# A change to a kernel

A Trainium2 kernel in Tile. Each change is traced through the code before it is run; then its result is given, and at the end why.

## The inputs

From the reference program:

~~~python
D_MODEL = 1024
BATCH = 1
SEQ = 128
DEPTH = 2
DEC_BATCH = 1
DEC_SEQ = 512
PAST_LEN = 128
GRID_W = 64
N_EVEN = (DEPTH + 1) // 2
N_ODD = DEPTH // 2
N_SUB = 3
HEAD_DIM = 64
N_RET = 8
RET_DK = 64
RET_DV = 64
RET_CHUNK = 128
RET_GN_EPS = 1e-5
N_Q = 8
N_KV = 2
Q_GROUP = N_Q // N_KV
Q_BLOCK = 128
ROPE_THETA = 10000.0
N_NA = 16
NA_KR_MAX = 8
NA_KC = 16
D_FF = 2816
EPS = 1e-6
RET_W = N_RET * RET_DK
RET_VW = N_RET * RET_DV
GQA_W = N_Q * HEAD_DIM
KV_W = N_KV * HEAD_DIM
AB_IN = 2 * RET_W + 2 * RET_VW + GQA_W + 2 * KV_W
AB_SPLITS = (RET_W, 2 * RET_W, 2 * RET_W + RET_VW, 2 * RET_W + 2 * RET_VW,
             2 * RET_W + 2 * RET_VW + GQA_W, 2 * RET_W + 2 * RET_VW + GQA_W + KV_W)
AB_OUT = RET_VW + GQA_W
NA_W = N_NA * HEAD_DIM
kernel_name = 'hybrid_flow_retention_gqa_natten'
_drawn_inputs = setup_inputs
def setup_inputs(seed: int = 0) -> dict:
    key = jax.random.key(seed)
    ks = jax.random.split(key, 26)
    def nrm(i, shape, scale):
        return jax.random.normal(ks[i], shape, jnp.float32) * scale
    D = D_MODEL
    decay_logit = jnp.log(2.0 ** (5.0 + jnp.arange(N_RET, dtype=jnp.float32)) - 1.0)
    return {
        'x_prompt': nrm(0, (BATCH, SEQ, D), 1.0),
        'x_sample': nrm(1, (DEC_BATCH, DEC_SEQ, D), 1.0),
        'cache_gqa_k': nrm(2, (DEC_BATCH, N_EVEN, PAST_LEN, N_KV, HEAD_DIM), 1.0),
        'cache_gqa_v': nrm(3, (DEC_BATCH, N_EVEN, PAST_LEN, N_KV, HEAD_DIM), 1.0),
        'state_ret_fwd': nrm(4, (DEC_BATCH, N_EVEN, N_RET, RET_DK, RET_DV), 0.5),
        'state_ret_bwd': nrm(5, (DEC_BATCH, N_EVEN, N_RET, RET_DK, RET_DV), 0.5),
        'cache_na_k': nrm(6, (DEC_BATCH, N_ODD, PAST_LEN, N_NA, HEAD_DIM), 1.0),
        'cache_na_v': nrm(7, (DEC_BATCH, N_ODD, PAST_LEN, N_NA, HEAD_DIM), 1.0),
        'c': nrm(8, (DEC_BATCH, D), 1.0),
        'c_ctx': nrm(9, (D,), 1.0),
        'mod_w': nrm(10, (DEPTH, D, 3 * N_SUB * D), 0.5 * D ** -0.5),
        'mod_b': nrm(11, (DEPTH, 3 * N_SUB * D), 0.02),
        'norm_pre': 1.0 + nrm(12, (DEPTH, N_SUB, D), 0.02),
        'norm_post': 1.0 + nrm(13, (DEPTH, N_SUB, D), 0.02),
        'ffn_w_in': nrm(14, (DEPTH, 2, D, 2 * D_FF), D ** -0.5),
        'ffn_w_out': nrm(15, (DEPTH, 2, D_FF, D), D_FF ** -0.5),
        'ab_w_in': nrm(16, (N_EVEN, D, AB_IN), D ** -0.5),
        'ab_w_out': nrm(17, (N_EVEN, AB_OUT, D), AB_OUT ** -0.5),
        'ret_decay_fwd': decay_logit[None, :] + nrm(18, (N_EVEN, N_RET), 0.1),
        'ret_decay_bwd': decay_logit[None, :] + nrm(19, (N_EVEN, N_RET), 0.1),
        'ret_gn': 1.0 + nrm(20, (N_EVEN, RET_VW), 0.02),
        'gqa_q_norm': 1.0 + nrm(21, (N_EVEN, HEAD_DIM), 0.02),
        'gqa_k_norm': 1.0 + nrm(22, (N_EVEN, HEAD_DIM), 0.02),
        'na_w_qkv': nrm(23, (N_ODD, D, 3 * NA_W), D ** -0.5),
        'na_w_out': nrm(24, (N_ODD, NA_W, D), NA_W ** -0.5),
        'na_rpb': nrm(25, (N_ODD, N_NA, 2 * NA_KR_MAX - 1, 2 * NA_KC - 1), 0.1),
    }
def setup_inputs(seed=0):
    import zlib
    import numpy as np
    out = dict(_drawn_inputs(seed))
    spreads = {}
    factors = {'cache_gqa_k': 5.477,
     'cache_gqa_v': 4.189,
     'norm_post': 5.704,
     'ret_gn': 8.0,
     'gqa_q_norm': 8.0,
     'gqa_k_norm': 3.494,
     'na_rpb': 5.276}
    for name, (base, spread) in spreads.items():
        noise = np.random.default_rng([zlib.crc32(name.encode()), seed]).standard_normal(out[name].shape)
        drawn = base * np.exp(spread * noise) if base else spread * noise
        out[name] = __import__('jax').numpy.asarray(drawn.astype(out[name].dtype))
    for name, factor in factors.items():
        out[name] = (out[name] * factor).astype(out[name].dtype)
    return out
~~~

## The kernel

This version passes the check below. Parts that the changes do not touch are left out, as marked.

~~~python
import itertools
from contextlib import ExitStack
import concourse.bass as bass
import concourse.tile as tile
from concourse import mybir
from concourse._compat import with_exitstack
F32 = mybir.dt.float32
F32R = mybir.dt.float32r
BF16 = mybir.dt.bfloat16
AF = mybir.ActivationFunctionType
ALU = mybir.AluOpType
AX = mybir.AxisListType
D = 1024
NK = D // 128
NT = 5
TOK = NT * 128
SAMPLE, PROMPT = 0, 1
D_FF = 2816
N_FF = D_FF // 128
PARTS = (2, 4, 4, 4, 4, 4)
EPS = 1e-6
W_BUFS = 5
# ... lines 23 to 28 stand in the diff
        self.nc, self.raw_pool, self.w_pool, self.specs = nc, raw_pool, w_pool, specs
        self.raws, self.ready = [], []
        self.n_dma = self.n_split = self.n_get = self.n_done = 0
        self.late, self.extra = late, {}
        self.limit = W_BUFS
    def load(self):
        if self.n_dma == len(self.specs):
            return
        k, n, srcs = self.specs[self.n_dma][1]
        raw = self.raw_pool.tile([128, 1024], F32, tag="raw", name="raw", bufs=RAW_BUFS)
        view = raw[:, :k * n].rearrange("p (k n) -> p k n", k=k)
        for p0, np_, c0, src in srcs:
            self.nc.sync.dma_start(out=view[p0:p0 + np_, :, c0:c0 + src.shape[-1]], in_=src)
        self.raws.append(raw)
        self.n_dma += 1
    def _room(self):
# ... lines 45 to 47 left out
        if key in self.late:
            return key in self.extra
        held = [k for k, _ in self.specs[self.n_done:self.n_split] if k not in self.late]
        return len(held) < self.limit
    def pump(self):
        while self.n_dma < min(len(self.specs), self.n_split + RAW_BUFS):
            self.load()
        while self._room():
            self.split()
            self.load()
    def split(self):
        key, (k, n, _) = self.specs[self.n_split]
        raw = self.raws.pop(0)
        if key in self.late:
            hi, lo = self.extra.pop(key)()
        else:
            hi = self.w_pool.tile([128, 1024], F32R, tag="whi", name="whi", bufs=W_BUFS)
            lo = self.w_pool.tile([128, 1024], F32R, tag="wlo", name="wlo", bufs=W_BUFS)
        self.nc.scalar.copy(hi[:, :k * n], raw[:, :k * n])
        self.nc.vector.tensor_tensor(
            out=lo[:, :k * n], in0=raw[:, :k * n], in1=hi[:, :k * n].bitcast(F32), op=ALU.subtract
        )
        self.ready.append(
            (hi[:, :k * n].rearrange("p (k n) -> p k n", k=k), lo[:, :k * n].rearrange("p (k n) -> p k n", k=k))
        )
        self.n_split += 1
    def get(self, key):
        assert self.specs[self.n_get][0] == key, (self.specs[self.n_get][0], key)
        self.n_get += 1
        return self.ready.pop(0)
# ... lines 78 to 80 left out
PASSES = ((0, 0), (0, 1), (1, 0))
GROUPS = ((0, 384), (384, 256))
def whole(src):
    return src.shape[1], src.shape[2], [(0, 128, 0, src)]
def kblock(w, k0, nk, c0, n):
    return w[k0 * 128:(k0 + nk) * 128, c0:c0 + n].rearrange("(k p) n -> p k n", p=128)
def merge(a, b, idle=None):
    ta, tb = sum(c for c, _ in a), sum(c for c, _ in b)
    qa, qb = [g for _, g in a], [g for _, g in b]
    da = db = 0.0
    while qa or qb:
        use_a = qa and (not qb or da * tb <= db * ta)
        q = qa if use_a else qb
        cost = next(q[0], None)
        if idle and not qa:
            idle()
        if cost is None:
            q.pop(0)
        elif use_a:
            da += cost
        else:
            db += cost
@with_exitstack
def hybrid_flow_kernel(ctx: ExitStack, tc: tile.TileContext, I, O, subs=None):
    nc = tc.nc
    subs = subs or [(l, s) for l in range(2) for s in range(3)]
    const = ctx.enter_context(tc.tile_pool(name="const", bufs=1))
    state = ctx.enter_context(tc.tile_pool(name="state", bufs=1))
    dram = ctx.enter_context(tc.tile_pool(name="dram", bufs=1, space=bass.MemoryType.DRAM))
    wpool = ctx.enter_context(tc.tile_pool(name="w", bufs=1))
    tokp = ctx.enter_context(tc.tile_pool(name="tok", bufs=2))
    small = ctx.enter_context(tc.tile_pool(name="small", bufs=4))
    cur = {}
    def bank(shape=(128, 512), dtype=F32):
        return cur["ps"].tile(list(shape), dtype, tag="ps", name="ps")
    def psum_pool():
        return tc.tile_pool(name="psum", bufs=8, space=bass.MemoryType.PSUM, reuse_waits="tile")
    def big(tag, shape, dtype=F32):
        return tokp.tile(list(shape), dtype, tag=tag, name=tag)
    specs = []
    def ffn_parts():
        f0, out = 0, []
        for n in PARTS:
            out.append(list(range(f0, f0 + n)))
            f0 += n
        return out
    late = set()
    def ffn_specs(l, j):
        wi, wo = I["ffn_w_in"][l, j], I["ffn_w_out"][l, j]
        first = not specs
        if first:
            for q in range(NK // 2):
                srcs = [(0, 128, 256 * u, kblock(wi, 2 * q, 2, u * D_FF, 256)) for u in range(2)]
                specs.append((("first", q), (2, 512, srcs)))
        for p, fts in enumerate(ffn_parts()):
            for f in fts if p or not first else ():
                for u in range(2):
                    specs.append((("in", l, j, f, u), whole(kblock(wi, 0, 8, u * D_FF + f * 128, 128))))
            if p < len(PARTS) - 1:
                for h in range(2):
                    for f in fts[::2]:
                        specs.append((("out", l, j, f, h), whole(kblock(wo, f, 2, h * 512, 512))))
            else:
                for f in fts:
                    specs.append((("out", l, j, f), whole(kblock(wo, f, 1, 0, 1024))))
                late.update(("out", l, j, f) for f in fts[-2:])
    AB_COLS = {"q": 0, "k": 512, "v": 1024, "g": 1536}
    def ab_specs():
        w, wo = I["ab_w_in"][0], I["ab_w_out"][0]
        for j in range(5):
            if j < 4:
                for n in "qkvg":
                    specs.append((("ab", n, j), whole(kblock(w, 0, 8, AB_COLS[n] + 128 * j, 128))))
            if j > 0:
                for n in GQA_BESIDE[j - 1]:
                    c0 = {"k": 2560, "v": 2688}.get(n)
                    specs.append((("gqa", n), whole(kblock(w, 0, 8, 2048 + 128 * n if c0 is None else c0, 128))))
        for k in (0, 2):
            for h in range(2):
                specs.append((("mo", 0, k, h), whole(kblock(wo, k, 2, h * 512, 512))))
        for j in (0, 2):
            for h in range(2):
                srcs = []
                for g in range(2):
                    r0 = 512 + 256 * g + 64 * j
                    src = wo[r0:r0 + 128, h * 512:(h + 1) * 512].rearrange("(k p) n -> p k n", p=64)
                    srcs.append((64 * g, 64, 0, src))
                specs.append((("mo", 0, 4 + j, h), (2, 512, srcs)))
        late.update(("mo", 0, k, h) for k, h in OUT_LATE)
    def na_specs():
        w, wo = I["na_w_qkv"][0], I["na_w_out"][0]
        for j in range(8):
            for n in range(3):
                specs.append((("na", n, j), whole(kblock(w, 0, 8, 1024 * n + 128 * j, 128))))
        for k in range(0, NK, 2):
            for h in range(2):
                specs.append((("mo", 1, k, h), whole(kblock(wo, k, 2, h * 512, 512))))
        late.update(("mo", 1, k, h) for k, h in OUT_LATE)
# ... lines 179 to 183 left out
    ident = const.tile([128, 128], F32, name="ident")
# ... lines 185 to 199 left out
    hT = [state.tile([128, NK, TOK], F32R, name=f"hT{i}") for i in range(2)]
    modrows = [[dram.tile([2, D], F32, name=f"mod{l}_{r}") for r in range(9)] for l in range(2)]
    nc.scalar.activation(out=cc, in_=craw, func=AF.Silu)
    def split(src, hi, lo):
        a = nc.scalar.copy(hi, src)
        return a, nc.vector.tensor_tensor(out=lo, in0=src, in1=hi.bitcast(F32), op=ALU.subtract)
# ... lines 206 to 210 left out
    def mod_gen(pool, todo):
        N, NQ = 512, 4
        units = [(l, r, h, q) for l, r in todo for h in range(D // N) for q in range(NQ)]
        raws, late = {}, []
        def load(i):
            if i < len(units):
                l, r, h, q = units[i]
                raw = pool.tile([128, 2, N], F32, tag="mraw", name="mraw", bufs=2)
# ... lines 219 to 221 left out
        for i, (l, r, h, q) in enumerate(units):
            load(i + 1)
            raw = raws.pop(i)
# ... lines 225 to 238 left out
            if q == NQ - 1:
                row = pool.tile([128, 256], F32, tag="mrow1", name="mrow1", bufs=2)
                c0 = r * D + h * N
# ... lines 242 to 248 left out
                def reduce(acc=acc, l=l, r=r, h=h, row=row):
# ... lines 250 to 258 left out
                    for c in range(2):
                        dst = modrows[l][r][c, h * N:(h + 1) * N].rearrange("(e n) -> e n", e=2)
# ... lines 261 to 295 left out
        for m, (src, c0, n) in zip(ms, pieces):
# ... lines 297 to 305 left out
    def post_norm(t, pieces, G, last=False):
        yg = big("tok", [128, D])
        r = rstd(pieces)
        for i, (src, c0, n) in enumerate(pieces):
            eng = nc.vector if src.space == bass.MemoryType.PSUM or (last and i) else nc.gpsimd
            eng.tensor_tensor(out=yg[:, c0:c0 + n], in0=src, in1=G[cond_of(t)][:, c0:c0 + n], op=ALU.mult)
        for c0, n in [(c0, n) for _, c0, n in pieces] if last else [(0, D)]:
# ... lines 313 to 321 left out
        ps = [bank([128, 4, 128]) for _ in range(2)]
# ... lines 323 to 338 left out
    def tail(emit, pieces, G, nxt, m, mid=None):
# ... lines 340 to 348 left out
        def turn(t):
            if nxt is not None:
                return to_feature(t, xn[t], m)
# ... lines 352 to 366 left out
    def finish(t):
        dst = O["y_sample"][0, t * 128:(t + 1) * 128, :] if t < 4 else O["y_prompt"][0]
# ... lines 369 to 391 left out
    def ffn(fp, l, s, pending, side, nxt, banks0=None):
# ... lines 393 to 395 left out
        G = m = None
# ... lines 397 to 412 left out
        for p, fts in enumerate(parts):
# ... lines 414 to 459 left out
            if p == 2:
                G = load_gate(l, s, 0.5)
# ... lines 462 to 472 left out
            if not last:
                for h in range(2):
                    ws = [stream.get(("out", l, j, f, h)) for f in fts[::2]]
                    for tiles in ((0, 1, 2), (3, 4)):
# ... lines 477 to 483 left out
                        for t in tiles:
                            dst = yacc[t][:, h * 512:(h + 1) * 512]
# ... lines 486 to 489 left out
            else:
# ... lines 491 to 504 left out
                def emit(t):
                    acc = [bank() for _ in range(2)]
                    cols = [slice(h * 512, (h + 1) * 512) for h in range(2)]
# ... lines 508 to 517 left out
                    for h in range(2):
                        dst = yacc[t][:, cols[h]]
# ... lines 520 to 525 left out
    def start(sp, l, s):
# ... lines 527 to 534 left out
        def load(ct):
            for kk in range(2):
                raw = raws[ct, kk] = sp.tile([128, 4, 2, 128], F32, tag="raw", name="raw", bufs=8)
# ... lines 538 to 553 left out
        for t in range(NT):
            xn = pre_norm(t)
            for half in range(2):
                ps = bank([128, 4, 128])
                for k in range(4):
                    c0 = (4 * half + k) * 128
# ... lines 560 to 659 left out
    def evac(banks, dst, scale=None):
# ... lines 661 to 665 left out
    def evac_f32(banks, dst, func=AF.Copy):
        for grp, (o, n) in enumerate(GROUPS):
            nc.scalar.activation(out=dst[:, o:o + n], in_=banks[grp], func=func)
    def mixer_ab(mp, mctx, pending, nxt):
        rctx, gctx = ExitStack(), ExitStack()
        rp = rctx.enter_context(tc.tile_pool(name="ret", bufs=1, reuse_waits="tile"))
        xctx = ExitStack()
        xp = xctx.enter_context(tc.tile_pool(name="retx", bufs=1, side="right", reuse_waits="tile"))
        def mt(shape=(128, TOK), dtype=F32):
            return mp.tile(list(shape), dtype, tag="m", name="m", bufs=10)
        def rt(shape=(128, TOK), dtype=F32):
            return rp.tile(list(shape), dtype, tag="r", name="r", bufs=6)
        def wt(tag, shape, dtype=F32):
            return wpool.tile(list(shape), dtype, tag=tag, name=tag, bufs=W_BUFS)
# ... lines 680 to 715 left out
        jobs, after = [], []
# ... lines 717 to 725 left out
        def project(j, banks=None):
            out = {}
            def steps():
                bs = banks
                for half, names in enumerate(("qk", "vg")):
# ... lines 731 to 736 left out
                    if half == 0:
# ... lines 738 to 740 left out
                        kp = out["kp"] = rp.tile([128, 128], F32, tag="kp", name="kp", bufs=2)
# ... lines 742 to 759 left out
        def retain(j, pr):
            def scores(hh, jt):
                qk, r = pr["qk"], slice(64 * hh, 64 * hh + 64)
                ps = bank()
                for n, (a, b) in enumerate(PASSES):
                    nc.tensor.matmul(
                        out=ps, lhsT=qk[r, 2 + a, jt * 128:(jt + 1) * 128], rhs=qk[r, b, 0:512],
                        start=(n == 0), stop=(n == 2),
                    )
                st = wt("wlo", [128, 512])
                nc.vector.tensor_tensor(
                    out=st, in0=ps, in1=tab[hh][:, 384 - 128 * jt:896 - 128 * jt], op=ALU.mult
                )
                S = wt("whi", [128, 2, 512], F32R)
                split(st, S[:, 0, :], S[:, 1, :])
                return S
# ... lines 776 to 801 left out
            def steps():
# ... lines 803 to 806 left out
                v2 = big("tok", [128, NT, 2, 128], F32R)
                pa, pb = bank([128, 4, 128]), bank([128, 1, 128])
# ... lines 809 to 819 left out
                items = [(hh, jt) for hh in range(2) for jt in range(4)]
# ... lines 821 to 833 left out
                nc.tensor.transpose(pk, pr["kp"], ident)
# ... lines 835 to 895 left out
        def group_norm(j, o, gate):
# ... lines 897 to 911 left out
            def back():
                pa, pb = spare_bank([128, 4, 128]), spare_bank([128, 128])
# ... lines 914 to 924 left out
        def token_major(gT):
            pa, pb = bank([128, 4, 128]), bank([128, 128])
# ... lines 927 to 929 left out
        def heads_in(n, gT):
# ... lines 931 to 934 left out
            def turn():
                pa, pb = token_major(gT)
                nc.scalar.copy(gt[:, 0:4].rearrange("p t h d -> p (t h d)"), pa)
                nc.scalar.copy(gt[:, 4].rearrange("p h d -> p (h d)"), pb)
# ... lines 939 to 952 left out
            def rope():
                t2 = tmp[:, 1, 0:512].rearrange("p (t h d) -> p t h d", t=4, h=2)
                for hh in range(2):
                    src = gt[:, 0:4, hh, :].rearrange("p t (a b e) -> p t a b e", a=2, b=2)
                    dst = t2[:, :, hh, :].rearrange("p t (a b e) -> p t a b e", a=2, b=2)
# ... lines 958 to 964 left out
            return [turn, norm, wait, scale, rope]
        def values_in(vT):
            def load():
                nc.sync.dma_start(out=v[:, 5, :], in_=I["cache_gqa_v"][0, 0].rearrange("s h d -> s (h d)"))
            def turn():
                pa, pb = token_major(vT)
                nc.scalar.copy(v[:, 0:4, :], pa)
                nc.scalar.copy(v[:, 4, :], pb)
                nc.sync.dma_start(out=O["new_gqa_v"][0, 0].rearrange("s h d -> s (h d)"), in_=v[:, 4, :])
            return [load, turn]
        def keys_in(gt):
            cache = mt([128, 1, 2, 64])
# ... lines 977 to 991 left out
            def turn(key, part, h, last):
                blk = st[key, part].rearrange("p b u d -> p b (u d)")
                n = blk.shape[1] // 2
                for i in range(0, n, 4):
                    m = min(4, n - i)
                    ps = bank([128, 4, 128], F32R)
                    for t in range(m):
                        nc.tensor.transpose(ps[:, t, :], blk[:, 2 * (i + t) + h, :], ident_r)
                    src = ps[:, 0:m, :].rearrange("p t d -> p (t d)").bitcast(F32)
                    if key == "c":
                        dst = kT2[:, part, h, 512:640]
                    elif i == 4:
                        dst = kPT[:, part, h, :]
                    else:
                        dst = kT2[:, part, h, 0:512]
                    if h:
                        nc.vector.tensor_copy(dst, src)
                    else:
                        nc.scalar.copy(dst, src)
                if last:
                    st.pop((key, part))
# ... lines 1013 to 1021 left out
        def queries_in(j):
# ... lines 1023 to 1027 left out
            def turn(hh):
                if hh == 0 and j % 2 == 0:
                    for i in range(2):
                        qT[2 * j + i] = mt(dtype=F32R)
                ps = spare_bank([128, 4, 128], F32R)
                for t in range(4):
                    nc.tensor.transpose(ps[:, t, :], stk[:, t, hh, :], ident_r)
                dst, src = qT[2 * j + hh][:, 0:512], ps.rearrange("p t d -> p (t d)").bitcast(F32)
                if hh:
                    nc.vector.tensor_copy(dst, src)
                else:
                    nc.scalar.copy(dst, src)
# ... lines 1040 to 1066 left out
        pr, gen = project(0, banks)
# ... lines 1068 to 1074 left out
        for j in range(4):
# ... lines 1076 to 1084 left out
            if j < 3:
                nx, gen = project(j + 1)
                beside.insert(0, (26100, gen))
            merge(beside, [(22000, retain(j, pr))], job)
            pr = nx
# ... lines 1090 to 1092 left out
        gp = gctx.enter_context(tc.tile_pool(name="gqa", bufs=1, reuse_waits="tile"))
# ... lines 1094 to 1101 left out
        with tc.tile_pool(name="psa", bufs=2, space=bass.MemoryType.PSUM, reuse_waits="tile") as pp:
            def pt_bank(shape=(128, 4, 128), dtype=F32):
                return pp.tile(list(shape), dtype, tag="pt", name="pt", bufs=3)
            spare_bank = pt_bank
            ptag = [0]
            def pt_tile():
                ptag[0] ^= 1
                return big(("tok", "xn")[ptag[0]], [128, 512])
            def scores(h, t, total):
                ps = pp.tile([128, 2, 512], F32, tag="sc", name="sc", bufs=2)
                q = qT[h][:, t * 128:(t + 1) * 128]
                for c in range(2):
                    for p in range(2):
                        nc.tensor.matmul(
                            out=ps[:, c, 0:320], lhsT=q, rhs=kT2[:, p, h // 4, c * 320:(c + 1) * 320],
                            start=(p == 0), stop=(p == 1),
                        )
                nb = small.tile([128, 1], F32, tag="nb", name="nb")
                nc.vector.tensor_reduce(out=nb, in_=ps[:, :, 0:320], axis=AX.XY, op=ALU.max)
                nc.vector.tensor_scalar(out=nb, in0=nb, scalar1=-0.125, scalar2=None, op0=ALU.mult)
                n = next(count) % 10
                P = gp.tile([128, 2, 320], F32, tag="P", name="P", bufs=6) if n < 6 else mt([128, 2, 320])
                nc.scalar.activation(out=P, in_=ps[:, :, 0:320], func=AF.Exp, scale=0.125, bias=nb, accum_out=total)
                return P.rearrange("p a b -> p (a b)")
            def turn(Ps, kt):
                ps = pt_bank()
                for i in range(4):
                    nc.tensor.transpose(ps[:, i, :], Ps[i][:, kt * 128:(kt + 1) * 128], ident)
                PT = pt_tile()
                if kt % 2:
                    nc.scalar.copy(PT, ps.rearrange("p i q -> p (i q)"))
                else:
                    nc.vector.tensor_copy(PT, ps.rearrange("p i q -> p (i q)"))
                return PT
            def weigh(acc, PT, kt):
                for g in range(2):
                    nc.tensor.matmul(
                        out=acc[64 * g:64 * g + 64, :], lhsT=v[:, kt if kt < 4 else 5, 64 * g:64 * g + 64],
                        rhs=PT[:, 256 * g:256 * g + 256], start=(kt == 0), stop=(kt == 4),
                    )
            def prompt():
                Ps = []
                for g in range(2):
                    ps = pp.tile([128, 4, 128], F32, tag="sc", name="sc", bufs=2)
# ... lines 1146 to 1153 left out
                    P = mt([128, 4, 128])
                    nc.vector.tensor_reduce(out=nb, in_=ps, axis=AX.X, op=ALU.max)
                    nc.vector.tensor_scalar(out=nb, in0=nb, scalar1=-0.125, scalar2=None, op0=ALU.mult)
                    for i in range(4):
                        nc.scalar.activation(
                            out=P[:, i, :], in_=ps[:, i, :], func=AF.Exp, scale=0.125, bias=nb[:, i], accum_out=sm[:, i]
                        )
                    nc.vector.reciprocal(out=sm, in_=sm)
                    nc.vector.tensor_tensor(out=P, in0=P, in1=sm.to_broadcast([128, 4, 128]), op=ALU.mult)
                    Ps.append(P)
                yield
                PT = []
                for g in range(2):
                    ps = pt_bank()
                    for i in range(4):
                        nc.tensor.transpose(ps[:, i, :], Ps[g][:, i, :], ident)
                    PT.append(pt_tile())
                    (nc.vector.tensor_copy if g else nc.scalar.copy)(PT[g], ps.rearrange("p i q -> p (i q)"))
                yield
                acc = pp.tile([128, 512], F32, tag="av", name="av", bufs=1)
                for g in range(2):
                    nc.tensor.matmul(
                        out=acc[64 * g:64 * g + 64, :], lhsT=v[:, 4, 64 * g:64 * g + 64], rhs=PT[g],
# ... lines 1177 to 1179 left out
                split(acc, hT[0][:, 4:8, 512:640], hT[1][:, 4:8, 512:640])
                yield
            units = [(h, q) for h in range(4) for q in range(2)]
            items = [(h + 4 * g, 2 * q + i) for h, q in units for g in range(2) for i in range(2)]
            side, Ps, sums, count = prompt(), [], {}, itertools.count()
            def more():
                n = len(Ps)
                if n < len(items):
                    if n % 4 == 0:
                        sums[n // 4] = small.tile([128, 4, 1], F32, tag="sums", name="sums", bufs=3)
                    Ps.append(scores(*items[n], sums[n // 4][:, n % 4]))
            for _ in range(4 + AHEAD):
                more()
            for n, (h, q) in enumerate(units):
                sm = sums.pop(n)
                nc.vector.reciprocal(out=sm, in_=sm)
                diag = wt("wlo", [128, 4, 128])
                nc.gpsimd.tensor_tensor(
                    out=diag, in0=ident.unsqueeze(1).to_broadcast([128, 4, 128]), in1=sm.to_broadcast([128, 4, 128]),
                    op=ALU.mult,
                )
                acc = pp.tile([128, 2, 256], F32, tag="av", name="av", bufs=1)
# ... lines 1202 to 1206 left out
                for kt in range(5):
                    PT = turn(Ps[4 * n:4 * n + 4], kt)
                    if kt:
                        weigh(acc[:, 0], late, kt - 1)
# ... lines 1211 to 1213 left out
                    late = PT
                weigh(acc[:, 0], late, 4)
                rs = wt("whi", [128, 2, 256])
                nc.scalar.copy(rs[:, 0], acc[:, 1])
                nc.vector.tensor_tensor(out=rs[:, 1], in0=acc[:, 0], in1=rs[:, 0], op=ALU.mult)
                split(rs[:, 1], *(hT[i][:, 4 + h, 256 * q:256 * q + 256] for i in range(2)))
                if n >= 4:
                    next(side, None)
                if n == 5:
                    G = load_gate(0, 1, 1.0)
        open_psum()
        stream.limit = W_BUFS
        gctx.close()
        wo = mctx.enter_context(tc.tile_pool(name="wo0", bufs=1, reuse_waits="tile"))
        return out_proj(0, wo, G, nxt, m)
    rel = dram.tile([16, 128, 384], F32, name="rel")
    def spread_bias(after):
# ... lines 1231 to 1233 left out
        zero = big("tok", [1, PAD])
# ... lines 1235 to 1238 left out
        nc.gpsimd.dma_start(out=flat[:, PAD + 16 * 465:], in_=zero)
        nc.gpsimd.dma_start(
            out=flat[:, PAD:PAD + 16 * 465], in_=I["na_rpb"][0].rearrange("h a b -> (h a b)").unsqueeze(0)
        )
        ap = flat[0:1, :]
        for c in range(16):
            nc.gpsimd.dma_start(
                out=rows[c], in_=bass.AP(ap.tensor, ap.offset + PAD - 1 - c, [[31, 240], [1, 48]])
            )
        by_head = rows.rearrange("c (h u) d -> h c u d", h=16)
        for r in range(8):
            nc.gpsimd.dma_start(
                out=rel[:, 16 * r:16 * r + 16, :].rearrange("h c (a d) -> h c a d", a=8), in_=by_head[:, :, 7 - r:15 - r]
# ... lines 1252 to 1279 stand in the diff
                    nc.gpsimd.tensor_tensor(
# ... lines 1281 to 1290 stand in the diff
                nc.sync.dma_start(out=t[:, i, :], in_=src[:, 128 * j:128 * j + 128])
            return t
        def project(j, banks=None):
            out = {"cache": load_ctx(j)}
            def steps():
                bb = banks[0:2] if banks else pair_banks()
                if not banks:
                    for u in range(2):
                        yield from col_steps(stream.get(("na", u, j)), bb[u])
                        if u == 0:
                            stream.done()
                q = out["q"] = ip.tile([128, 2, TOK], F32R, tag="q", name="q", bufs=2)
                k = out["k"] = ip.tile([128, 2, 896], F32R, tag="k", name="k", bufs=2)
                for src, dst in zip(by_block(bb[0]), zip(*(by_block_of(q[:, i, 0:512], q[:, i, 512:640]) for i in range(2)))):
                    split(src, *dst)
                for src, dst in zip(by_block(bb[1]), zip(*(by_block_of(k[:, i, 128:640], k[:, i, 768:896]) for i in range(2)))):
                    split(src, *dst)
                kp = out["kp"] = ip.tile([128, 128], F32, tag="kp", name="kp", bufs=2)
                nc.scalar.copy(kp, bb[1][1][:, 128:256])
                if not banks:
                    stream.done()
                bv = banks[2] if banks else pair_banks()[0]
                if not banks:
                    yield from col_steps(stream.get(("na", 2, j)), bv)
                vT = out["vT"] = mt()
                for src, dst in zip(by_block(bv), by_block_of(vT[:, 0:512], vT[:, 512:640])):
                    nc.scalar.copy(dst, src)
                if not banks:
                    stream.done()
                yield 10
            return out, steps()
        def by_block(banks):
            grid = [x_.rearrange("p (r m c) -> p r m c", c=16, m=4) for x_ in (banks[0], banks[1][:, 0:128])]
            return grid + [banks[1][:, 128:256]]
# ... lines 1325 to 1355 stand in the diff
                for i, (a, b) in enumerate(PASSES):
                    nc.tensor.matmul(
# ... lines 1358 to 1364 stand in the diff
                    out=P[:, 0:n], in0=ps[:, 0:n], in1=bias[hh][:, c0:c0 + n], scale=0.125, scalar=-3.0e38,
                    op0=ALU.add, op1=ALU.max, accum_out=mx,
                )
                nc.vector.tensor_scalar(out=mx, in0=mx, scalar1=-1.0, scalar2=None, op0=ALU.mult)
# ... lines 1369 to 1376 stand in the diff
                    nc.tensor.transpose(
# ... lines 1378 to 1400 stand in the diff
                    r = slice(64 * hh, 64 * hh + 64)
                    for n, (a, b) in enumerate(PASSES):
                        nc.tensor.matmul(
                            out=ps[hh], lhsT=pr["q"][r, a, 512:640], rhs=pr["k"][r, b, 768:896],
                            start=(n == 0), stop=(n == 2),
# ... lines 1406 to 1412 stand in the diff
                for hh in range(2):
                    nc.scalar.activation(
                        out=P[:, hh, :], in_=ps[hh], func=AF.Exp, scale=0.125, bias=nb[:, hh], accum_out=sm[:, hh]
# ... lines 1416 to 1470 stand in the diff
        load_bias(1)
        banks, _ = lead([("na", n, 0) for n in range(3)] + [None], pending)
        bias = [big("xn", [128, 1280]) for _ in range(2)]
# ... lines 1474 to 1479 stand in the diff
        stream.limit = 3
        stream.done(3)
# ... lines 1482 to 1488 stand in the diff
                for i in range(7):
                    split(cTs[i], hT[0][:, i, :], hT[1][:, i, :])
                for _ in attend(j, pr):
                    pass
# ... lines 1493 to 1499 stand in the diff
    def open_psum():
        cur["ctx"] = ExitStack()
        cur["ps"] = cur["ctx"].enter_context(psum_pool())
    open_psum()
    stream = Stream(nc, wpool, wpool, specs, late)
    pending = None
    rows_of = lambda l, s: [(l, 3 * s + r) for r in range(3)]
    for i, (l, s) in enumerate(subs):
        nxt = subs[i + 1] if i + 1 < len(subs) else None
        if s == 1:
            with ExitStack() as mctx:
                mp = mctx.enter_context(tc.tile_pool(name=f"mix{l}", bufs=1, reuse_waits="tile"))
                pending = (mixer_ab if l == 0 else mixer_na)(mp, mctx, pending, nxt)
        else:
# ... lines 1514 to 1519 left out
            if i == 0:
                with tc.tile_pool(name="start", bufs=1) as sp:
                    banks0 = start(sp, l, s)
            with tc.tile_pool(name=f"ffn{l}{s}", bufs=1, reuse_waits="tile") as fp:
                pending = ffn(fp, l, s, pending, (mod_gen(fp, todo), 8 * len(todo) + 2) if todo else None, nxt, banks0)
    cur["ctx"].close()
def host_tables():
# ... lines 1527 to 1529 left out
    t = {"identity": np.eye(128, dtype=f)}
    t["lag"] = (np.arange(896)[None, :] - 384 - p[:, None]).astype(f)
    cols = [128 * n + p + 1 for n in range(4)] + [512 - 128 * n - p for n in range(4)] + [127 - p, p]
    t["posc"] = np.stack(cols, axis=1).astype(f)
    inv = f(10000.0) ** (-np.arange(16, dtype=f) / f(16))
    n = np.arange(512)
    tab = np.zeros((2, 512, 2, 2, 16), f)
    for a, pos in enumerate((n // 64, n % 64)):
# ... lines 1538 to 1543 left out
    for tile_, c0, w in ((0, 0, 32), (1, 0, 48), (3, 32, 32)):
        q = 16 * tile_ + p % 16
        first = np.clip(q - 8, 0, 48)[:, None]
        key = c0 + np.arange(w)[None, :]
        ms.append(np.where((key >= first) & (key < first + 16), 0.0, -1e30))
# ... lines 1549 to 1556 left out
_OUTS = [
    ("y_prompt", (1, 128, 1024)), ("y_sample", (1, 512, 1024)), ("new_gqa_k", (1, 1, 128, 2, 64)),
    ("new_gqa_v", (1, 1, 128, 2, 64)), ("new_ret_fwd", (1, 1, 8, 64, 64)), ("new_ret_bwd", (1, 1, 8, 64, 64)),
    ("new_na_k", (1, 1, 128, 16, 64)), ("new_na_v", (1, 1, 128, 16, 64)),
]
def kernel(**inputs):
    import numpy as _np
    import concourse.bacc as _bacc
    from concourse.bass_utils import run_bass_kernel_spmd as _run
# ... lines 1566 to 1569 left out
    for name, a in named.items():
        arrays[f"in_{name}_dram"] = a
        I[name] = nc.dram_tensor(f"in_{name}_dram", a.shape, mybir.dt.from_np(a.dtype), kind="ExternalInput").ap()
    for i, (name, shape) in enumerate(_OUTS):
        O[name] = nc.dram_tensor(f"out_{i}_dram", shape, F32, kind="ExternalOutput").ap()
# ... lines 1575 to 1578 left out
~~~

## The check

Each version is built for the chip and then run in the instruction-level simulator with its race detector on. The run must end, and the outputs must be finite and agree with the reference within bounds. A version can fail by a data race, a semaphore race, a deadlock, NaN or inf, wrong values, a read of memory that it has not written, or a refusal by the build. The simulator fills memory that was never written with NaN and refuses most reads of bytes that still belong to an earlier tile. Tile gives a tile its slot at its first write; tiles of one tag take their slots in the order in which the code first writes them, while other ready work may be reordered; a deadlock over slots is found when the kernel is built.

## Change 1, to the kernel above

~~~diff
--- before.py
+++ after.py
@@ -23,6 +23,8 @@
 RAW_BUFS = 3
 GQA_BESIDE = (("k", 0), ("v", 1), (2,), (3,))
 AHEAD = 2
+NA_P = 2
+NA_LAG = 4
 OUT_LATE = ((4, 1), (6, 0), (6, 1))
 class Stream:
     def __init__(self, nc, raw_pool, w_pool, specs, late):
@@ -1252,28 +1254,32 @@
             )
     def mixer_na(mp, mctx, pending, nxt):
         def mt(shape=(128, TOK), dtype=F32):
-            return mp.tile(list(shape), dtype, tag="m", name="m", bufs=10)
+            return mp.tile(list(shape), dtype, tag="m", name="m", bufs=9)
         ictx = ExitStack()
         ip = ictx.enter_context(tc.tile_pool(name="na", bufs=1, reuse_waits="tile"))
-        turn_ = [0]
-        def sp(shape):
-            turn_[0] ^= 1
-            return state.tile(list(shape), F32, tag=f"G{turn_[0]}", name=f"G{turn_[0]}")
-        def wt(tag, shape, dtype=F32R):
-            return wpool.tile(list(shape), dtype, tag=tag, name=tag, bufs=W_BUFS)
+        turn_ = itertools.count()
+        def p_tile():
+            n = next(turn_) % (2 + NA_P)
+            if n < 2:
+                return state.tile([128, 2, 512], F32, tag=f"G{n}", name=f"G{n}")
+            return ip.tile([128, 2, 512], F32, tag="P", name="P", bufs=NA_P)
+        def wt(tag, shape):
+            return wpool.tile(list(shape), F32, tag=tag, name=tag, bufs=W_BUFS)
         mask = ip.tile([128, 112], F32, tag="mask", name="mask", bufs=1)
         nc.sync.dma_start(out=mask, in_=I["na_mask"])
         WIN = ((256, 0, 384), (640, 0, 512), (768, 256, 512), (0, 384, 384))
         raw = {}
         def load_bias(h):
-            if h >= 16:
-                return
             t = raw[h] = ip.tile([128, 8, 48], F32, tag="braw", name="braw", bufs=2)
             nc.sync.dma_start(out=t, in_=rel[h].rearrange("p (a c) -> p a c", a=8))
-        def make_bias(h):
-            b, t = bias[h % 2], raw.pop(h)
-            nc.gpsimd.tensor_scalar(out=t, in0=t, scalar1=8.0, scalar2=None, op0=ALU.mult)
-            for c0, n, o, m0 in ((384, 32, 16, 0), (768, 48, 0, 32), (0, 32, 0, 80)):
+        def make_bias(j, m):
+            if j == 8 or m == 2:
+                return
+            for h in (2 * j, 2 * j + 1):
+                b, t = bias[h % 2], raw[h]
+                if m == 0:
+                    nc.gpsimd.tensor_scalar(out=t, in0=t, scalar1=8.0, scalar2=None, op0=ALU.mult)
+                c0, n, o, m0 = ((384, 32, 16, 0), (768, 48, 0, 32), None, (0, 32, 0, 80))[m]
                 for i in range(n // 16):
                     cols = slice(o + 16 * i, o + 16 * i + 16)
                     mk = mask[:, m0 + 16 * i:m0 + 16 * i + 16]
@@ -1281,10 +1287,9 @@
                         out=b[:, c0 + 128 * i:c0 + 128 * i + 128].rearrange("p (a c) -> p a c", a=8),
                         in0=t[:, :, cols], in1=mk.unsqueeze(1).to_broadcast([128, 8, 16]), op=ALU.add,
                     )
-            load_bias(h + 2)
+                if m == 3 and h + 2 < 16:
+                    load_bias(h + 2)
         def load_ctx(j):
-            if j >= 8:
-                return None
             t = ip.tile([128, 2, 128], F32, tag="cache", name="cache", bufs=2)
             for i, n in enumerate(("cache_na_k", "cache_na_v")):
                 src = I[n][0, 0].rearrange("s h d -> s (h d)")
@@ -1325,31 +1330,33 @@
         def by_block_of(sample, prompt):
             grid = sample.rearrange("p (m r c) -> p r m c", m=4, r=8)
             return [grid[:, 0:6], grid[:, 6:8], prompt]
+        queue = []
         def attend(j, pr):
-            v2 = cx = None
-            cT = mt()
-            cTs.append(cT)
+            v2 = big("tok", [128, NT, 128])
+            if j < 7:
+                cTs.append(mt())
             def operands():
-                nonlocal v2, cx
-                v2 = big("tok", [128, 2, NT, 128], F32R)
                 pa, pb = bank([128, 4, 128]), bank([128, 3, 128])
                 for b in range(4):
                     nc.tensor.transpose(pa[:, b, :], pr["vT"][:, 128 * b:128 * b + 128], ident)
-                nc.tensor.transpose(pb[:, 0, :], pr["vT"][:, 512:640], ident)
-                nc.tensor.transpose(pb[:, 1, :], pr["kp"], ident)
-                nc.tensor.transpose(pb[:, 2, :], pr["cache"][:, 0, :], ident)
-                split(pa, v2[:, 0, 0:4, :], v2[:, 1, 0:4, :])
-                cx = ip.tile([128, 2, 128], F32R, tag="cx", name="cx", bufs=2)
+                nc.tensor.transpose(pb[:, 0, :], pr["cache"][:, 0, :], ident)
+                nc.tensor.transpose(pb[:, 1, :], pr["vT"][:, 512:640], ident)
+                nc.tensor.transpose(pb[:, 2, :], pr["kp"], ident)
                 for c0 in (0, 640):
-                    split(pb[:, 2, :], *(pr["k"][:, i, c0:c0 + 128] for i in range(2)))
-                split(pr["cache"][:, 1, :], cx[:, 0, :], cx[:, 1, :])
-                split(pb[:, 0, :], v2[:, 0, 4, :], v2[:, 1, 4, :])
-                new = ip.tile([128, 2, 128], F32, tag="new", name="new", bufs=2)
-                nc.scalar.copy(new, pb[:, 0:2, :])
-                for i, n in enumerate(("new_na_v", "new_na_k")):
+                    split(pb[:, 0, :], *(pr["k"][:, i, c0:c0 + 128] for i in range(2)))
+                nc.scalar.copy(v2[:, 0:4, :], pa)
+                nc.scalar.copy(v2[:, 4, :], pb[:, 1, :])
+                new = ip.tile([128, 128], F32, tag="new", name="new", bufs=1)
+                nc.scalar.copy(new, pb[:, 2, :])
+                for src, n in ((v2[:, 4, :], "new_na_v"), (new, "new_na_k")):
                     dst = O[n][0, 0].rearrange("s h d -> s (h d)")
-                    nc.sync.dma_start(out=dst[:, 128 * j:128 * j + 128], in_=new[:, i, :])
-            def scores(hh, m):
+                    nc.sync.dma_start(out=dst[:, 128 * j:128 * j + 128], in_=src)
+            def result(src, cols):
+                if j < 7:
+                    nc.scalar.copy(cols(cTs[j]), src)
+                else:
+                    split(src, *(cols(hT[i][:, 7, :]) for i in range(2)))
+            def scores(hh, m, P):
                 r = slice(64 * hh, 64 * hh + 64)
                 c0, k0, n = WIN[m]
                 ps = bank()
@@ -1358,7 +1365,6 @@
                         out=ps[:, 0:n], lhsT=pr["q"][r, a, 128 * m:128 * m + 128], rhs=pr["k"][r, b, k0:k0 + n],
                         start=(i == 0), stop=(i == 2),
                     )
-                P = sp([128, 512])
                 mx = small.tile([128, 1], F32, tag="nb", name="nb")
                 sm = small.tile([128, 1], F32, tag="sm", name="sm")
                 nc.vector.tensor_tensor_reduce(
@@ -1369,8 +1375,8 @@
                 nc.scalar.activation(out=P[:, 0:n], in_=P[:, 0:n], func=AF.Exp, bias=mx, accum_out=sm)
                 nc.vector.reciprocal(out=sm, in_=sm)
                 nc.vector.tensor_scalar(out=P[:, 0:n], in0=P[:, 0:n], scalar1=sm, scalar2=None, op0=ALU.mult)
-                return P
-            def turn(m, P, PT):
+                return 160 * (n // 128)
+            def turn(hh, m, P, PT):
                 n = WIN[m][2] // 128
                 ps = bank([128, 4, 128])
                 for i in range(n):
@@ -1378,23 +1384,29 @@
                         ps[:, i if m < 2 else n - 1 - i, :], P[:, 128 * i:128 * i + 128], ident
                     )
                 c0 = (m % 2) * 128
-                split(ps[:, 0:n, :], PT[0][:, 0:n, c0:c0 + 128], PT[1][:, 0:n, c0:c0 + 128])
-            def weigh(hh, pair, PT, acc):
+                if hh:
+                    nc.scalar.copy(PT[hh][:, 0:n, c0:c0 + 128], ps[:, 0:n, :])
+                else:
+                    nc.vector.tensor_copy(PT[hh][:, 0:n, c0:c0 + 128], ps[:, 0:n, :])
+                return 107 * n
+            def weigh(pair, PT):
                 blocks = (0, 1, 2) if pair == 0 else (3, 2, 1)
                 short = slice(128, 256) if pair == 0 else slice(0, 128)
+                acc = bank([128, 256])
                 for slot in range(4):
                     c = short if slot == 3 else slice(0, 256)
-                    for a, b in PASSES:
-                        v = cx[:, a, :] if slot == 0 else v2[:, a, blocks[slot - 1], :]
+                    for hh in range(2):
+                        r = slice(64 * hh, 64 * hh + 64)
+                        v = pr["cache"][:, 1, r] if slot == 0 else v2[:, blocks[slot - 1], r]
                         nc.tensor.matmul(
-                            out=acc[:, hh, c], lhsT=v, rhs=PT[b][:, slot, c],
-                            start=(slot == 0 and (a, b) == (0, 0)), stop=(slot == 3 and (a, b) == PASSES[-1]),
+                            out=acc[r, c], lhsT=v, rhs=PT[hh][:, slot, c], start=(slot == 0), stop=(slot == 3)
                         )
-                r = slice(64 * hh, 64 * hh + 64)
-                dst = cT[r, 0:512].rearrange("p (r m c) -> p m r c", r=8, m=4)[:, 2 * pair:2 * pair + 2]
-                src = acc[r, hh, :].rearrange("p (m r c) -> p m r c", m=2, r=8)
                 for i in range(2):
-                    nc.scalar.copy(dst[:, i], src[:, i])
+                    result(
+                        acc[:, 128 * i:128 * i + 128].rearrange("p (r c) -> p r c", r=8),
+                        lambda t: t[:, 0:512].rearrange("p (r m c) -> p m r c", r=8, m=4)[:, 2 * pair + i],
+                    )
+                return 1800
             def prompt():
                 ps = [bank([128, 128]) for _ in range(2)]
                 for hh in range(2):
@@ -1406,7 +1418,7 @@
                         )
                 nb = small.tile([128, 2, 1], F32, tag="nb2", name="nb2", bufs=2)
                 sm = small.tile([128, 2, 1], F32, tag="sm2", name="sm2", bufs=2)
-                P = sp([128, 2, 128])
+                P = p_tile()[:, :, 0:128]
                 for hh in range(2):
                     nc.vector.tensor_reduce(out=nb[:, hh], in_=ps[hh], axis=AX.X, op=ALU.max)
                 nc.vector.tensor_scalar(out=nb, in0=nb, scalar1=-0.125, scalar2=None, op0=ALU.mult)
@@ -1416,55 +1428,44 @@
                     )
                 nc.vector.reciprocal(out=sm, in_=sm)
                 nc.vector.tensor_tensor(out=P, in0=P, in1=sm.to_broadcast([128, 2, 128]), op=ALU.mult)
-                return P
-            def prompt_out(P):
-                ps = bank([128, 2, 128])
-                for hh in range(2):
-                    nc.tensor.transpose(ps[:, hh, :], P[:, hh, :], ident)
-                PT = [wt(t, [128, 256]) for t in ("whi", "wlo")]
-                split(ps.rearrange("p h q -> p (h q)"), PT[0], PT[1])
-                yield 220
-                acc = bank([128, 2, 128])
-                for n, (a, b) in enumerate(PASSES):
-                    nc.tensor.matmul(
-                        out=acc.rearrange("p h q -> p (h q)"), lhsT=v2[:, a, 4, :], rhs=PT[b],
-                        start=(n == 0), stop=(n == 2),
-                    )
-                for hh in range(2):
-                    r = slice(64 * hh, 64 * hh + 64)
-                    nc.scalar.copy(cT[r, 512:640], acc[r, hh, :])
+                PT = None
+                def turned():
+                    nonlocal PT
+                    ps = bank([128, 2, 128])
+                    for hh in range(2):
+                        nc.tensor.transpose(ps[:, hh, :], P[:, hh, :], ident)
+                    PT = ip.tile([128, 2, 128], F32, tag="pp", name="pp", bufs=1)
+                    nc.scalar.copy(PT, ps)
+                    return 220
+                def weighed():
+                    acc = bank([128, 128])
+                    for hh in range(2):
+                        r = slice(64 * hh, 64 * hh + 64)
+                        nc.tensor.matmul(out=acc[r], lhsT=v2[:, 4, r], rhs=PT[:, hh, :], start=True, stop=True)
+                    result(acc, lambda t: t[:, 512:640])
+                    return 270
+                queue.extend([turned, weighed])
             def steps():
-                for hh in range(2):
-                    make_bias(2 * j + hh)
                 operands()
                 yield 800
-                yield 10
-                items = [(hh, 2 * pair + i) for pair in range(2) for hh in range(2) for i in range(2)]
-                Ps, late, acc, PT = {}, None, None, None
-                for n in range(len(items) + 1):
-                    if n < len(items):
-                        Ps[n] = scores(*items[n])
-                        yield 720
-                    if n >= 1:
-                        hh, m = items[n - 1]
-                        if m % 2 == 0:
-                            PT = [wt(t, [128, 4, 256]) for t in ("whi", "wlo")]
-                            if hh == 0:
-                                acc_new = bank([128, 2, 256])
-                        turn(m, Ps.pop(n - 1), PT)
-                        yield 400
-                        if late:
-                            weigh(*late)
-                            yield 1300
-                            late = None
-                        if m % 2:
-                            late = (hh, m // 2, PT, acc_new)
-                P = prompt()
+                prompt()
                 yield 650
-                weigh(*late)
-                yield 1300
-                yield from prompt_out(P)
-                yield 330
+                for m in range(4):
+                    if m % 2 == 0:
+                        PT = [wt(t, [128, 4, 256]) for t in ("whi", "wlo")]
+                    P = p_tile()
+                    for hh in range(2):
+                        yield scores(hh, m, P[:, hh])
+                        queue.append(lambda hh=hh, m=m, P=P, PT=PT: turn(hh, m, P[:, hh], PT))
+                        while len(queue) > NA_LAG:
+                            yield queue.pop(0)()
+                    if m != 1:
+                        make_bias(j + 1, (0, None, 1, 3)[m])
+                    if m % 2:
+                        queue.append(lambda pair=m // 2, PT=PT: weigh(pair, PT))
+                if j == 7:
+                    while queue:
+                        yield queue.pop(0)()
             return steps()
         cTs = []
         load_bias(0)
@@ -1474,6 +1475,8 @@
         for b in bias:
             for c0 in (256, 640, 1152):
                 nc.gpsimd.memset(b[:, c0:c0 + 128], 0.0)
+        for i in (0, 1, 3):
+            make_bias(0, i)
         pr, gen = project(0, banks)
         for _ in gen:
             pass
@@ -1482,7 +1485,7 @@
         for j in range(8):
             if j < 7:
                 nx, gen = project(j + 1)
-                merge([(19600, gen)], [(16000, attend(j, pr))])
+                merge([(19600, gen)], [(13000, attend(j, pr))])
                 pr = nx
             else:
                 m = load_pre(*nxt) if nxt else None
@@ -1493,7 +1496,6 @@
         stream.limit = W_BUFS
         stream.pump()
         G = load_gate(1, 1, 1.0)
-        split(cTs[7], hT[0][:, 7, :], hT[1][:, 7, :])
         ictx.close()
         wo = mctx.enter_context(tc.tile_pool(name="wo1", bufs=1, reuse_waits="tile"))
         return out_proj(1, wo, G, nxt, m)
~~~

### Trace

1. The diff, hunk by hunk.
 - Constants `NA_P = 2` and `NA_LAG = 4` are added.
 - Tag `m` in the `mix1` pool goes from 10 to 9 buffers.
 - `sp` becomes `p_tile`: tags `G0`, `G1`, then `P` (bufs 2), each [128, 2, 512] F32. `wt` now gives F32 tiles.
 - `make_bias(j, m)` rebuilds one window of both `bias` tiles at a time. The guards in `load_bias` and `load_ctx` move or go.
 - `attend` gets a shared `queue`, a `v2` of [128, 5, 128] F32 on `tok`, `cTs` entries only for j < 7, no `cx`, a smaller `new`, and a helper `result`.
 - `scores` fills a slice of P. `turn` copies into `PT[hh]`. `weigh` uses one [128, 256] bank with each head on its own 64 partitions. `prompt` queues `turned` and `weighed`, with a `pp` tile.
 - `steps` defers turns and weighs through `queue` and empties it only under `if j == 7:`.
 - Three `make_bias(0, i)` calls come before the loop. The merge weight changes. The trailing `split(cTs[7], ...)` is removed.

2. Bias windows. Block m=0 reads columns 256:640, m=1 640:1152, m=2 768:1280, m=3 0:384. `make_bias(j + 1, 0)` writes 384:640 after the m=0 scores, whose window alone covers it. Index 1 writes 768:1152 after m=2, past both of its readers. Index 3 writes 0:256 after m=3. The zero blocks at 256, 640 and 1152 stay. The `None` entry is never unpacked, because m == 2 returns first and the calls pass 0, 1 and 3. For j=0 the three early calls fill everything. `raw[h]` is scaled once, at m == 0, and is replaced only after its last use at m == 3, under `h + 2 < 16`. The order holds.

3. The queue, run by hand for j=0, starting empty.
 - `prompt()` gives [T, W].
 - m=0 adds t00 and t10: length 4, nothing popped.
 - m=1 adds t01 and pops T, adds t11 and pops W. Then w0 is appended: [t00, t10, t01, t11, w0].
 - m=2 adds t02 (6) and pops t00 and t10. It adds t12 and pops t01.
 - m=3 adds t03 and pops t11, adds t13 and pops w0. Then w1 is appended.
 - At the end five entries remain: [t02, t12, t03, t13, w1].
 For j=1 `prompt` makes seven. Adding t00 pops four and leaves [w1, T, W, t00]. Adding t10 pops w1. The state is then [T, W, t00, t10], as for j=0, so every j below 7 ends with the same five entries.

4. Do the P slots hold? There are five P tiles per j, in a rotation of four. Tile 5 (the j=1 prompt) takes the slot of tile 1 (m=0), whose turns ran during m=2. Tile 6 takes that of tile 2 (m=1), turned by m=3. Tile 7 (m=1 of j=1) takes that of tile 3 (m=2), whose t02 and t12 were popped in m=0 of j=1. Every release lies earlier in code. `PT` is first written by t00 or t02, always behind the previous weigh in the FIFO, and `stream.limit = 3` leaves two of the five `whi`/`wlo` slots.

5. Other carried tiles. w1 of j reads `v2` and `cache` of j while j+1 has its own; both tags have two buffers. `load_ctx(j + 2)` stands in code before w1 of j, but w1 of j does not need that load, so the DMA is merely delayed. `pp` has one buffer, and `turned` of j+1 follows `weighed` of j. No slot cycle shows.

6. Operands of the new matmuls: `lhsT` is F32 SBUF with 64 columns, `rhs` F32, output `acc[r, c]` at partition 0 or 64. The Trainium skill, on PSUM, puts `first_mm` clearing at bank × written quadrants. The two heads occupy quadrants 0-1 and 2-3, so the second `start` does not clear the first head's bits. Slot 0 covers all 256 columns before the short slot 3. This is legal and sound.

7. Tag `m` with nine buffers: at j=6 it holds no more than cT0 to cT6 plus vT6 and vT7, nine. It fits. The pool growth is about 3 KiB per partition and the total cannot be formed from the printed lines.

8. Who writes `cTs[6]` before it is read? The else branch of the loop, complete between the last hunk and the printed lines, is `m = load_pre(...)`, then `for i in range(7): split(cTs[i], hT[0][:, i, :], hT[1][:, i, :])`, then `for _ in attend(j, pr)`. By step 3, `merge` at j=6 exhausts `attend(6)` with [t02, t12, t03, t13, w1] still in the list. Draining stands under `if j == 7:` inside `steps`, so it is not done for j=6.

9. What is missing at that split? `weighed` of j=6 has written columns 512:640 and w0 has written m 0 and 1 of the `(r m c)` view. w1 alone writes m 2 and 3: 32 of every 64 columns in 0:512, 256 columns in all. `nc.scalar.copy(hi, src)` reads all 640 columns. w1's closure is called only inside `attend(7)`, after the split instructions have been traced. Dependencies follow traced order, so the split gets no wait on a write that does not yet exist, while w1's write is ordered behind the split's read. Is there another writer? `cTs[6]` comes from `mt()` and nothing clears it. The bytes are either never written or those of an earlier `vT` in that slot.

10. Do earlier entries share this? cTs[0] to cTs[5] have their w1 popped in m=0 of the next attend, before j=7. For j=7, `result` writes hT directly, and `while queue` drains it before `out_proj`. Only index 6 is hit, and on every schedule.

11. Weighing: bias timing, P rotation, PSUM flags and slot counts close. The split of `cTs[6]` reads 256 columns before their only writer is issued, on every schedule. Wrong values would follow downstream, but the unwritten read should be met first. A space refusal stays possible but unsupported. The forecast is a refused read of unwritten or stale bytes.

Verdict before the run: it reads memory that it has not written, or goes out of bounds (chance of passing: 3 in 100).

### Result

The version read memory that it had not written, or went out of bounds.

~~~text
RuntimeError: Attempt to read data for sbuf tensor m_20000 (id: 1973) accessed memory that's potentially conflicting with
  - m_19136 (line 1257, id: 1871)
~~~

## Trying a fix

Steps 8 and 9 found this fault. m_20000 fits cTs[6], read by its split before w1 fills it; m_19136, made by mt (line 1257), is the earlier tile in that slot. The repair must put that split behind w1, which attend(7) pops.

~~~diff
--- before.py
+++ after.py
@@ -1490,8 +1490,9 @@
             else:
                 m = load_pre(*nxt) if nxt else None
-                for i in range(7):
+                for i in range(6):
                     split(cTs[i], hT[0][:, i, :], hT[1][:, i, :])
                 for _ in attend(j, pr):
                     pass
+                split(cTs[6], hT[0][:, 6, :], hT[1][:, 6, :])
         stream.limit = W_BUFS
         stream.pump()
~~~

Attend(7) pops w1 of j=6 in its m=0 turn, so all 640 columns of cTs[6] have a traced writer before the moved split, and out_proj still comes later. cTs[6] lives longer, but attend(7) takes no new m tile, so nine buffers suffice and no space is added. The remaining risk is a fault in attend(7) or out_proj that the stopped run hid; the traced windows and block orders make that unlikely. Chance of passing: 91 in 100.

The patched version passed the check.

The run confirms that `split(cTs[6], ...)` behind `attend(7)` cures the fault: the patched version passed, but was not run on a chip. It keeps `NA_LAG` and the queue carried from j=6. It gives up the place of that one split before `attend(7)`: it now stands behind the whole drain, not just behind w1. Draining under `j >= 6` would be another place to mend, untried, at the cost of that carry.

## Why change 1 failed

Two rules decide: the check refuses most reads of bytes that still belong to an earlier tile, the `nc.scalar.copy` of this split among them, and in Tile a read gets no wait on a write that the code issues later. Before the change, `attend` held its own last `weigh` and `prompt_out`, so each `cT` was complete when its generator ended.

By the code's order a chip would be harmed too: stale columns would enter `hT` block 6 and the output projection (not run).

The trace in hindsight. Steps 8 and 9 decided it, on the queue count of step 3; these three hold when recounted.

Step 9 left open whether the bytes were never written or an earlier tile's; the message settles the latter. Step 7 left the space total open; the failing version was built and simulated, so it fitted. The trace named no second fault, and the patched version showed none.

To carry over. When a change defers work through a queue that outlives its generator, list what is still queued at each exit and check every consumer outside the generator, above all at the last trip before the drain.
